# A change to a kernel

A Trainium2 kernel in Tile. Each change is traced through the code before it is run; then its result is given, and at the end why.

## The inputs

From the reference program:

~~~python
D_MODEL = 1024
BATCH = 1
SEQ = 2048
DEPTH = 1
HEAD_DIM = 64
ATTN_WIDTH = D_MODEL // 2
CONV_WIDTH = D_MODEL // 4
POOL_WIDTH = D_MODEL // 4
MIX_WIDTH = ATTN_WIDTH + CONV_WIDTH + POOL_WIDTH
N_Q_HEADS = ATTN_WIDTH // HEAD_DIM
N_KV_HEADS = 2
KV_WIDTH = N_KV_HEADS * HEAD_DIM
CONV_K = 3
POOL_WINDOWS = (2, 4, 8, 16)
POOL_GROUP = POOL_WIDTH // len(POOL_WINDOWS)
IN_WIDTH = ATTN_WIDTH + 2 * KV_WIDTH + 3 * CONV_WIDTH + POOL_WIDTH
D_FF = 4 * D_MODEL
WINDOW = 128
BLOCK = 128
N_BUCKETS = 32
MAX_DISTANCE = 128
EPS = 1e-6
NEG = -1e30
kernel_name = "hymba_style_conv_swa_pool_hybrid"
_drawn_inputs = setup_inputs
def setup_inputs(seed: int = 0) -> dict:
    key = jax.random.key(seed)
    ks = jax.random.split(key, 14)
    f32 = jnp.float32
    nrm = lambda k, shape, s: jax.random.normal(k, shape, f32) * s
    return {
        "x": nrm(ks[0], (BATCH, SEQ, D_MODEL), 1.0),
        "norm1": 1.0 + nrm(ks[1], (DEPTH, D_MODEL), 0.02),
        "w_in": nrm(ks[2], (DEPTH, D_MODEL, IN_WIDTH), D_MODEL ** -0.5),
        "conv_w": nrm(ks[3], (DEPTH, CONV_K, CONV_WIDTH), CONV_K ** -0.5),
        "sinks": nrm(ks[4], (DEPTH, N_Q_HEADS), 0.5),
        "pool_w": nrm(ks[5], (DEPTH, len(POOL_WINDOWS), POOL_GROUP, POOL_GROUP), POOL_GROUP ** -0.5),
        "pool_scale": 1.0 + nrm(ks[6], (DEPTH, POOL_WIDTH), 0.02),
        "w_out": nrm(ks[7], (DEPTH, MIX_WIDTH, D_MODEL), MIX_WIDTH ** -0.5),
        "norm2": 1.0 + nrm(ks[8], (DEPTH, D_MODEL), 0.02),
        "w1": nrm(ks[9], (DEPTH, D_MODEL, D_FF), D_MODEL ** -0.5),
        "w2": nrm(ks[10], (DEPTH, D_FF, D_MODEL), D_FF ** -0.5),
        "rel_bias": nrm(ks[11], (N_BUCKETS, N_Q_HEADS), 0.2),
        "final_norm": 1.0 + nrm(ks[12], (D_MODEL,), 0.02),
    }
def setup_inputs(seed=0):
    import zlib
    import numpy as np
    out = dict(_drawn_inputs(seed))
    spreads = {}
    factors = {'norm1': 3.039,
     'sinks': 64.0,
     'pool_scale': 30.387,
     'norm2': 13.27,
     'rel_bias': 3.468,
     'final_norm': 8.313}
    for name, (base, spread) in spreads.items():
        noise = np.random.default_rng([zlib.crc32(name.encode()), seed]).standard_normal(out[name].shape)
        drawn = base * np.exp(spread * noise) if base else spread * noise
        out[name] = __import__('jax').numpy.asarray(drawn.astype(out[name].dtype))
    for name, factor in factors.items():
        out[name] = (out[name] * factor).astype(out[name].dtype)
    return out
~~~

## The kernel

This version passes the check below. Parts that the changes do not touch are left out, as marked.

~~~python
import math
from contextlib import ExitStack
import numpy as np
import concourse.bass as bass
import concourse.tile as tile
from concourse import mybir
from concourse._compat import with_exitstack
from concourse.masks import make_identity
F32 = mybir.dt.float32
F32R = mybir.dt.float32r
I32 = mybir.dt.int32
AF = mybir.ActivationFunctionType
ALU = mybir.AluOpType
AX = mybir.AxisListType
PSUM = bass.MemoryType.PSUM
DRAM = bass.MemoryType.DRAM
P = 128
D = 1024
KC = D // P
S = 2048
T = 512
NB = S // T
HD = 64
NH = 8
NKV = 2
DFF = 4096
NBUCKET = 32
MAXDIST = 128
WINDOW = 128
EPS = 1e-6
NEG = -1e30
POOL_WINDOWS = (2, 4, 8, 16)
ELEN = 384
OPS = ("B11", "T2", "B21", "T3", "T1", "T4", "B22")
OPS2 = ("B11", "T1", "T2", "T3", "B22", "B21", "T4")
WITH = {"B11": "A11", "B21": "A12", "T2": "S2", "T3": "S3", "T1": "S1", "B22": "S4", "T4": "A22"}
PG1, PG2, PGF = 0, 8, 16
PCW = 24
PPS = 30
PIW = 32
PIC = 34
PSK = PIC + 32
NPAR = PSK + NH
IN_ORDER = (4, 0, 1, 5, 2, 3, 12, 13, 8, 10, 6, 9, 11, 7)
HC = KC // 2
TM, TH = 2 * T, T
NP = S // TM
NQ = DFF // P // 2
RING, LEAD = 6, 5
ON_DVE = ((2, 5), (5,))
SUM_POOL = ("S1", "S2")
FIRST = ((0, 1, 2), (0, 3, 4), (3, 5, 6), (5, 7, 8))
NEARLY = 5
NTAKE = 4
LAST_DVE = range(28, 44, 2)
NKEEP = NQ - RING
def f32(ap):
    return ap.bitcast(F32)
@with_exitstack
def tile_trunk(
    ctx: ExitStack,
    tc: tile.TileContext,
    xT: bass.AP,
    win: bass.AP,
    wout: bass.AP,
    w1: bass.AP,
    w2: bass.AP,
    par: bass.AP,
    rel: bass.AP,
    oneh: bass.AP,
    pw: bass.AP,
    outT: bass.AP,
):
    nc = tc.nc
    pe, act, dve, gp, sp = nc.tensor, nc.scalar, nc.vector, nc.gpsimd, nc.sync
    cst = ctx.enter_context(tc.tile_pool(name="cst", bufs=1, side="left"))
    wp = ctx.enter_context(tc.tile_pool(name="wp", bufs=2, side="left"))
    dr = ctx.enter_context(tc.tile_pool(name="dr", bufs=1, space=DRAM))
    def opened(name, **kw):
        st = ExitStack()
        return st.enter_context(tc.tile_pool(name=name, reuse_waits="tile", **kw)), st
    raw_src, plan, late = [], [], []
    def plan_load(src):
        raw_src.append(src)
        return len(raw_src) - 1
    def halves(t):
        return t[:, : HC * P], t[:, HC * P :]
    for b in range(NB):
        for t in [win[c] for c in IN_ORDER] + [wout[c] for c in range(KC)]:
            plan += [(plan_load(h), None) for h in halves(t)]
    N1 = len(plan)
    ssum, on_dve = {}, {N1 - N1 // NB + i for i in LAST_DVE}
    def groups(p):
        return [[0, 1]] + [[q] for q in range(2, NQ)] if p else [[q] for q in range(NQ)]
    def plan_group(p, qs):
        if p:
            for i, o in enumerate(OPS):
                for q in qs:
                    n = WITH[o]
                    a = {"A11": w1[2 * q][:, : HC * P], "A12": w1[2 * q][:, HC * P :],
                         "A21": w1[2 * q + 1][:, : HC * P], "A22": w1[2 * q + 1][:, HC * P :]}
                    if i in ON_DVE[p]:
                        on_dve.add(len(plan))
                    plan.append((plan_load(a[n] if n in a else ssum[q, n]), None))
            return
        q = qs[0]
        a = dict(zip(("A11", "A12", "A21", "A22"), halves(w1[2 * q]) + halves(w1[2 * q + 1])))
        on_dve.update(len(plan) + i for i in ON_DVE[p])
        at = {n: plan_load(a[n]) for n in ("A11", "A21", "A22", "A12")}
        at["last"] = WITH[OPS[-1]]
        for o in OPS:
            if WITH[o][0] == "S":
                ssum[q, WITH[o]] = dr.tile([P, HC * P], F32, name=f"ss_{q}_{o}")
            plan.append((at, (q, WITH[o])))
    def plan_second(q, n):
        a = {"A11": w2[q, 0, 0], "A12": w2[q, 0, 1], "A21": w2[q, 1, 0], "A22": w2[q, 1, 1]}
        if n in a:
            plan.append((plan_load(a[n]), None))
            return
        x, y, op = {
# ... lines 121 to 123 left out
        if n in ("S1", "S2"):
            ssum[q, "2" + n] = dr.tile([P, HC * P], F32, name=f"st_{q}_{n}")
        r = [plan_load(a[m] if m in a else ssum[q, "2" + m]) for m in (x, y)]
        plan.append((r, (op, ssum.get((q, "2" + n)))))
    for p in range(NP):
        for qs in groups(p):
            plan_group(p, qs)
    N2 = len(plan)
    for o in OPS2:
        for q in range(NQ):
            plan_second(q, WITH[o])
    last_use = {}
    for j, (r, what) in enumerate(plan):
        if what is None:
            last_use[r] = j
        elif j >= N2:
            last_use.update({m: j for m in r})
        else:
# ... lines 142 to 146 left out
    NRAW = 6
    pT = pZ = None
    def w_load():
        i = len(raws)
        if i == len(raw_src):
            return False
        if len(ring) < NRAW or last_use[ring[-NRAW]] < len(parts):
            t = wp.tile([P, HC * P], F32, tag="raw", name=f"wr{i}", bufs=NRAW)
            sp.dma_start(t, raw_src[i])
            raws.append(t)
            ring.append(i)
            return True
        return False
    def raw(i):
        while len(raws) <= i:
            assert w_load()
        return raws[i]
    def w_sum(name, a, b, op, out=None):
        t = wp.tile([P, HC * P], F32, tag="ws", name=f"{name}_{len(parts)}", bufs=4) if out is None else out
        (gp if name in SUM_POOL else dve).tensor_tensor(out=t, in0=a, in1=b, op=op)
        sums[name] = t
    def w_src(j, r, what):
        if what is None:
            return raw(r)
        if j >= N2:
            op, keep = what
            a, b = [raw(m) for m in r]
            t = wp.tile([P, HC * P], F32, tag="ws", name=f"s2_{j}", bufs=4)
            gp.tensor_tensor(out=t, in0=a, in1=b, op=op)
            if keep is not None:
                late.append(lambda: sp.dma_start(keep, t))
            return t
        key, n = what
        if n[0] == "A":
            return raw(r[n])
        if not sums:
            a11, a21, a22 = [raw(r[f"A{i}"]) for i in (11, 21, 22)]
            w_sum("S1", a21, a22, ALU.add)
            w_sum("S2", sums["S1"], a11, ALU.subtract)
            w_sum("S3", a11, a21, ALU.subtract, a21)
        if n == "S4":
# ... lines 188 to 191 left out
    def w_split(eng=None):
        j = len(parts)
        r, what = plan[j]
        src = w_src(j, r, what).rearrange("p (k c) -> p k c", k=HC)
        if j < N2 and what and what[1] == r["last"]:
            sums.clear()
        k = NQ - (len(plan) - j)
        if 0 <= k < NKEEP:
            hi, lo = [pZ.tile([P, HC, P], F32R, tag=f"z{a}{k}", name=f"w{a}{j}") for a in "hl"]
        else:
            hi, lo = [wp.tile([P, HC, P], F32R, tag=f"w{a}", name=f"w{a}{j}", bufs=RING) for a in "hl"]
        if eng is None:
            eng = dve if j in on_dve else gp
        act.copy(hi, src)
        eng.tensor_tensor(out=lo, in0=src, in1=f32(hi), op=ALU.subtract)
        parts.append((hi, lo))
        while w_load():
            pass
    used = [0]
    def w_next(ahead=LEAD):
        i = used[0]
        used[0] += 1
        while len(parts) <= min(i + ahead, len(plan) - 1):
            w_split()
        flush()
        return parts[i]
    def flush():
        while late:
            late.pop(0)()
    def mm3(ps, hi, lo, xh, xl, first, last):
        pe.matmul(ps, hi, xh, start=first, stop=False)
        pe.matmul(ps, hi, xl, start=False, stop=False)
        return pe.matmul(ps, lo, xh, start=False, stop=last)
    prm = cst.tile([P, NPAR], F32, name="prm")
    ident = cst.tile([P, P], F32, name="ident")
    ones = cst.tile([P, 1], F32, name="ones")
    rstd2 = cst.tile([P, S // P], F32, name="rstd2")
    x1s = [dr.tile([P, S], F32, name=f"x1s_{k}") for k in range(KC)]
    x2s = {
        (p, o): dr.tile([P, HC, TH], F32, name=f"x2s_{p}_{o}") for p in range(NP) for o in OPS
    }
    hop = {(o, q): dr.tile([P, NP, TH], F32, name=f"hop_{o}_{q}") for o in OPS for q in range(NQ)}
    esc = dr.tile([NH, P, ELEN], F32, name="esc")
    rows = {a: dr.tile([1, S], F32, name=f"row_{a}") for a in ("n1", "n2")}
    pA, sA = opened("pA", bufs=1, side="right")
    pB, sB = opened("pB", bufs=1, side="left")
    ps_mm, s1 = opened("ps_mm", bufs=3, space=PSUM)
    ps_sc, s2 = opened("ps_sc", bufs=1, space=PSUM)
    ps_tr, s3 = opened("ps_tr", bufs=2, space=PSUM)
    ps_av, s4 = opened("ps_av", bufs=1, space=PSUM)
    def tmp(name):
        return pB.tile([P, T], F32, tag="tmp", name=name, bufs=4)
    def starts(w):
        return [min(o, w - P) for o in range(0, w, P)]
    def rstd_of(acc, r, offs, psp, tag, name):
        n = r.shape[-1]
        ps = psp.tile([P, T], F32, tag=tag, name=f"pst_{name}")
        for j, o in enumerate(offs):
            pe.matmul(ps[:, j : j + 1], acc[:, o : o + P], ones, start=True, stop=True)
        v, y, t = [cst.tile([P, 6], F32, tag=f"n{a}", name=f"n{a}_{name}", bufs=2)[:, :n] for a in "vyt"]
        dve.tensor_scalar(out=t, in0=ps[:, :n], scalar1=EPS, scalar2=None, op0=ALU.add)
        dve.tensor_scalar(out=v, in0=ps[:, :n], scalar1=EPS, scalar2=-0.5, op0=ALU.add, op1=ALU.mult)
        dve.tensor_scalar(
            out=y.bitcast(I32), in0=t.bitcast(I32), scalar1=-0.5, scalar2=1597463007.0,
            op0=ALU.mult, op1=ALU.add,
        )
        for it in range(3):
            dve.tensor_tensor(out=t, in0=y, in1=y, op=ALU.mult)
            dve.tensor_tensor(out=t, in0=t, in1=v, op=ALU.mult)
            dve.scalar_tensor_tensor(
                out=(r if it == 2 else y), in0=t, scalar=1.5, in1=y, op0=ALU.add, op1=ALU.mult
            )
    def row_store(r, a, t0, w, psp, tag, name, t):
        n = r.shape[-1]
        ps = psp.tile([P, T], F32, tag=tag, name=f"pr_{name}")
        pe.transpose(ps[:n, :P], r, ident)
        t = t[:n, :P]
        act.copy(t, ps[:n, :P])
        m, rest = w // P, w % P
        row = rows[a][:, t0 : t0 + w]
        def store():
            sp.dma_start(row[:, : m * P].rearrange("o (n u) -> (o n) u", n=m), t[:m])
            if rest:
                sp.dma_start(row[:, m * P :], t[m : m + 1, P - rest :])
        late.append(store)
    def row_load(out, a, t0):
        w = out.shape[-1]
        sp.dma_start(out, rows[a][:, t0 : t0 + w].to_broadcast([P, w]))
    def bcast(r, w, psp, tag, name):
        ps = psp.tile([P, T], F32, tag=tag, name=f"pbc_{name}")[:, :w]
        for j, o in enumerate(starts(w)):
            a = j * P - o
            pe.matmul(ps[:, j * P : o + P], r[:, j : j + 1].to_broadcast([P, P]), ident[:, a:], start=True, stop=True)
        return ps
    xr, xhl, rbs, nacc = {}, {}, {}, {}
    def norm_load(b, k):
        t = pA.tile([P, T], F32, tag="xr", name=f"xr{b}_{k}", bufs=KC)
        sp.dma_start(t, xT[k * P : (k + 1) * P, b * T : (b + 1) * T])
        xr[b, k] = t
    def norm_square(b, k, eng):
        if k == 0:
            nacc[b] = pB.tile([P, T], F32, tag="acc", name=f"acc{b}")
            act.activation(nacc[b], xr[b, k], AF.Square)
            return
        sq = tmp(f"sq{b}_{k}")
        act.activation(sq, xr[b, k], AF.Square)
        eng.tensor_tensor(out=nacc[b], in0=nacc[b], in1=sq, op=ALU.add)
    nr = {}
    def norm_rstd(b):
        nr[b] = cst.tile([P, 4], F32, tag="nr", name=f"r1_{b}", bufs=2)
        rstd_of(nacc[b], nr[b], starts(T), ps_tr, "tr", f"n1_{b}")
    def norm_bcast(b):
        rbs[b] = pB.tile([P, T], F32, tag="rb", name=f"rb{b}")
        if b == 0:
            act.copy(rbs[b], bcast(nr[b], T, ps_tr, "tr", f"n1_{b}"))
        else:
            row_load(rbs[b], "n1", b * T)
    def norm_apply(b, k):
        if k == 0:
            xhl[b] = (
                pA.tile([P, KC, T], F32R, tag="xh", name=f"xh{b}"), pA.tile([P, KC, T], F32R, tag="xl", name=f"xl{b}")
# ... lines 313 to 325 left out
    bias = pA.tile([P, NH, 2 * P], F32, name="bias")
    oh = pA.tile([P, ELEN], F32, tag="pth", name="oh", bufs=3)
    rl = pA.tile([P, NH], F32, name="rl")
    def load_bias():
        gp.memset(oh, 0.0)
        gp.memset(rl, 1.0)
        act.dma_start(oh[0 : NBUCKET + 1], oneh)
        act.dma_start(rl[0:NBUCKET], rel)
    def build_bias():
        for h in range(NH):
            ps = ps_tr.tile([P, T], F32, tag="tr", name=f"pse{h}")
            pe.matmul(ps[:, :ELEN], rl[:, h : h + 1].to_broadcast([P, P]), oh, start=True, stop=True)
            e = tmp(f"e{h}")[:, :ELEN]
            act.copy(e, ps[:, :ELEN])
            sp.dma_start(esc[h], e)
    def skew_bias():
        full = esc[:]
        skew = bass.AP(full.tensor, full.offset + P - 1, [[ELEN - 1, P], [P * ELEN, NH], [1, 2 * P]])
        sp.dma_start(bias, skew)
    dve.memset(ones, 1.0 / D)
    warm = cst.tile([P, 1], F32, name="warm")
    act.dma_start(prm, par)
    act.activation(warm, ones, AF.Exp)
    for k in range(KC):
        norm_load(0, k)
        if k in (0, 2, 4):
# ... lines 352 to 355 left out
    make_identity(nc, ident)
    for k in range(KC + 2):
        if k < KC:
            norm_apply(0, k)
        if k < 6:
            w_split(dve)
        if k >= 2:
            norm_square(0, k - 2, gp)
    pwh = pA.tile([P, 2, P], F32R, name="pwh")
    pwl = pA.tile([P, 2, P], F32R, name="pwl")
    pwr = pA.tile([P, 2, P], F32, tag="ptl", name="pwr", bufs=3)
    gp.memset(pwr, 0.0)
    def load_pw():
        for g in range(4):
            o = (g % 2) * 64
            sp.dma_start(pwr[o : o + 64, g // 2, o : o + 64], pw[g])
    def build_pw():
        act.copy(pwh, pwr)
        dve.tensor_tensor(out=pwl, in0=pwr, in1=f32(pwh), op=ALU.subtract)
    Kd = pA.tile([P, 4, P + T], F32R, name="Kd")
    VV = pA.tile([P, 5, NKV, P], F32R, name="VV")
    uu = pB.tile([P, 2, 2 + T], F32, name="uu")
    pp = pB.tile([P, 2, 16 + T], F32, name="pp")
    mxh = pB.tile([P, KC, T], F32R, name="mxh")
    mxl = pB.tile([P, KC, T], F32R, name="mxl")
    gp.memset(uu[:, :, 0:2], 0.0)
    gp.memset(pp[:, :, 0:16], 0.0)
    first = {}
    latest = [None]
    def start_first(tiles):
        ws = [(w_next(0), w_next(0)) for _ in tiles]
        xh, xl = xhl[0]
        pss = [ps_mm.tile([P, T], F32, tag="mm", name=f"pj0_{i}") for i in tiles]
        for step in range(KC + 2 * len(tiles) - 2):
            for n, (w, ps) in enumerate(zip(ws, pss)):
                k = step - 2 * n
                if 0 <= k < KC:
                    hi, lo = w[k // HC]
                    mm3(ps, hi[:, k % HC], lo[:, k % HC], xh[:, k], xl[:, k], k == 0, k == KC - 1)
        first.update(zip(tiles, pss))
    def proj(b, i, mid=None, bank=None):
        if b == 0 and i in first:
            ps = first[i]
            flush()
        else:
            xh, xl = xhl[b]
            ps = ps_mm.tile([P, T], F32, tag="mm", name=f"pj{b}_{i}") if bank is None else bank
            for k in range(KC):
                if k % HC == 0:
                    hi, lo = w_next()
                if k == HC and mid:
                    mid()
                latest[0] = mm3(ps, hi[:, k % HC], lo[:, k % HC], xh[:, k], xl[:, k], k == 0, k == KC - 1)
        return ps
    def scaled(b, i, ps):
        if b:
            return ps
        z = pB.tile([P, T], F32, tag="xo", name=f"z{i}", bufs=2)
        dve.tensor_tensor(out=z, in0=ps, in1=rbs[0], op=ALU.mult)
        return z
# ... lines 416 to 431 left out
    def do_v(b, ps):
# ... lines 433 to 437 left out
        pt = ps_tr.tile([P, T], F32, tag="tr", name=f"pvt{b}")
# ... lines 439 to 445 left out
    Q = {}
    def do_q(b, i, ps):
        q = pA.tile([P, 2, T], F32R, tag=f"q{i}", name=f"q{b}_{i}")
        ql = tmp(f"ql{b}_{i}")
        for a in range(2):
            o = a * 64
            act.copy(q[o : o + 64, a], ps[o : o + 64])
            dve.tensor_tensor(
                out=ql[o : o + 64].bitcast(F32R), in0=ps[o : o + 64], in1=f32(q[o : o + 64, a]), op=ALU.subtract
            )
            z = 64 - o
            late.append(lambda o=o, z=z, a=a: sp.dma_start(f32(q[z : z + 64, a]), ql[o : o + 64]))
        Q[b, i] = q
    def att_scores(b, j, g):
        k0 = P if (b == 0 and j == 0) else 0
        n = 2 * P - k0
        sc = ps_sc.tile([P, 4, 2 * P], F32, tag="sc", name=f"sc{b}_{j}_{g}")
# ... lines 463 to 468 left out
        s = pA.tile([P, 4, 2 * P + 1], F32, tag="s", name=f"s{b}_{j}_{g}", bufs=2)
# ... lines 470 to 474 left out
        nm = cst.tile([P, 4], F32, tag="nm", name=f"nm{b}_{j}_{g}", bufs=2)
        den = cst.tile([P, 4], F32, tag="den", name=f"den{b}_{j}_{g}", bufs=2)
        rd = cst.tile([P, 4], F32, tag="rd", name=f"rd{b}_{j}_{g}", bufs=2)
# ... lines 478 to 487 left out
    def att_trans(b, j, g, s):
        pts = []
        for kh in range(1 if (b == 0 and j == 0) else 0, 2):
            ps = ps_tr.tile([P, T], F32, tag="tr", name=f"pt{b}_{j}_{g}_{kh}")
            for m in range(4):
                pe.transpose(ps[:, m * P : (m + 1) * P], s[:, m, kh * P : (kh + 1) * P], ident)
            ph = pA.tile([P, T], F32R, tag="pth", name=f"pth{b}_{j}_{g}_{kh}", bufs=3)
            pl = pA.tile([P, T], F32R, tag="ptl", name=f"ptl{b}_{j}_{g}_{kh}", bufs=3)
            act.copy(ph, ps)
            dve.tensor_tensor(out=pl, in0=ps, in1=f32(ph), op=ALU.subtract)
            pts.append((kh, ph, pl))
        return b, j, g, pts
    def att_av(b, j, g, pts):
        av = ps_av.tile([P, T], F32, tag="av", name=f"av{b}_{j}_{g}")
        for n, (kh, ph, pl) in enumerate(pts):
            pe.matmul(av, VV[:, j + kh, g], ph, start=(n == 0), stop=False)
            pe.matmul(av, VV[:, j + kh, g], pl, start=False, stop=(n == len(pts) - 1))
        return b, j, g, av
    def att_out(b, j, g, av, eng):
        rows, other = slice(g * HD, (g + 1) * HD), slice((1 - g) * HD, (2 - g) * HD)
        o = tmp(f"ao{b}_{j}_{g}")[rows]
        act.copy(o, av[other])
        dve.tensor_tensor(out=o, in0=av[rows], in1=o, op=ALU.add)
        o = o.rearrange("p (m q) -> p m q", m=4)
        hi = mxh[rows, 4:8, j * P : (j + 1) * P]
        lo = mxl[rows, 4:8, j * P : (j + 1) * P]
        act.copy(hi, o)
        eng.tensor_tensor(out=lo, in0=o, in1=f32(hi), op=ALU.subtract)
    ct = {}
    def do_C(b, i, ps):
        ct[i] = tmp(f"ct{b}_{i}")
        act.copy(ct[i], ps)
    def do_hc(b, i, ps):
        if b:
            gp.tensor_copy(uu[:, i, 0:2], uu[:, i, T : T + 2])
        (dve if b else gp).tensor_tensor(out=uu[:, i, 2:], in0=ps, in1=ct[i], op=ALU.mult)
        y = pB.tile([P, T], F32, tag="cy", name=f"cy{b}_{i}", bufs=1)
        w = [prm[:, PCW + 3 * i + n : PCW + 3 * i + n + 1] for n in range(3)]
        act.activation(y, uu[:, i, 2 : 2 + T], AF.Copy, scale=w[2])
        for n in (1, 0):
            dve.scalar_tensor_tensor(
                out=y, in0=uu[:, i, n : n + T], scalar=w[n], in1=y, op0=ALU.mult, op1=ALU.add
            )
        ct["y", i] = y
    def do_B(b, i, ps):
        o = tmp(f"bo{b}_{i}")
        dve.tensor_tensor(out=o, in0=ps, in1=ct["y", i], op=ALU.mult)
        act.copy(mxh[:, 2 + i], o)
        gp.tensor_tensor(out=mxl[:, 2 + i], in0=o, in1=f32(mxh[:, 2 + i]), op=ALU.subtract)
    def do_p(b, i, ps):
# ... lines 538 to 540 left out
        x = pp[:, i]
        def add(o, src, rows, lo, sh, dst0=0):
            gp.tensor_tensor(
                out=o[rows, lo:], in0=src[rows, lo:], in1=src[rows, lo - sh : 16 + T - sh], op=ALU.add
            )
        a = pB.tile([P, 16 + T], F32, tag="ps0", name=f"ps0{b}_{i}", bufs=1)
        c = pB.tile([P, 16 + T], F32, tag="ps1", name=f"ps1{b}_{i}", bufs=1)
# ... lines 548 to 552 left out
        else:
# ... lines 554 to 556 left out
            add(c, a, dn, 16, 8)
        ct["s", i] = ((up, c), (dn, c)) if i == 0 else ((up, a), (dn, c))
    def do_pool(b, i):
        o = tmp(f"po{b}_{i}")
        x = pp[:, i]
        for rows, c in ct["s", i]:
            dve.scalar_tensor_tensor(
                out=o[rows], in0=c[rows, 16:], scalar=prm[rows, PIW + i : PIW + i + 1], in1=x[rows, 16:],
                op0=ALU.mult, op1=ALU.subtract,
            )
            if b == 0:
                ic = prm[rows, PIC + 16 * i : PIC + 16 * i + 16]
                dve.tensor_tensor(out=o[rows, 0:16], in0=c[rows, 16:32], in1=ic, op=ALU.mult)
                dve.tensor_tensor(out=o[rows, 0:16], in0=o[rows, 0:16], in1=x[rows, 16:32], op=ALU.subtract)
        oh = tmp(f"poh{b}_{i}").bitcast(F32R)
        ol = tmp(f"pol{b}_{i}").bitcast(F32R)
        act.copy(oh, o)
        gp.tensor_tensor(out=ol, in0=o, in1=f32(oh), op=ALU.subtract)
        ct["p", i] = (oh, ol)
    def do_pmix(b, i):
        oh, ol = ct["p", i]
        ps = ps_tr.tile([P, T], F32, tag="tr", name=f"ppm{b}_{i}")
        mm3(ps, pwh[:, i], pwl[:, i], oh, ol, True, True)
        sc = prm[:, PPS + i : PPS + i + 1]
        act.activation(mxh[:, i], ps, AF.Copy, scale=sc)
        dve.scalar_tensor_tensor(
            out=mxl[:, i], in0=ps, scalar=sc, in1=f32(mxh[:, i]), op0=ALU.mult, op1=ALU.subtract
        )
    acc2 = {}
    def out_proj(b, c):
        xo = pB.tile([P, T], F32, tag="xo", name=f"xo{b}_{c}", bufs=2)
        ps = ps_mm.tile([P, T], F32, tag="mm", name=f"po{b}_{c}")
        for k in range(KC):
            if k % HC == 0:
                hi, lo = w_next()
            if k == 0:
                sp.dma_start(xo, xT[c * P : (c + 1) * P, b * T : (b + 1) * T])
            mm3(ps, hi[:, k % HC], lo[:, k % HC], mxh[:, k], mxl[:, k], k == 0, k == KC - 1)
        dve.tensor_tensor(out=xo, in0=ps, in1=xo, op=ALU.add)
        late.append(lambda: sp.dma_start(x1s[c][:, b * T : (b + 1) * T], xo))
        if c == 0:
            acc2[b] = cst.tile([P, T], F32, tag="acc2", name=f"acc2_{b}")
            act.activation(acc2[b], xo, AF.Square)
        else:
            sq = tmp(f"sr{b}_{c}")
            act.activation(sq, xo, AF.Square)
            gp.tensor_tensor(out=acc2[b], in0=acc2[b], in1=sq, op=ALU.add)
    rb2, hbs = {}, {}
    pX = None
    def norm2_rstd(b, psp, tag):
        rstd_of(acc2[b], rstd2[:, 4 * b : 4 * b + 4], starts(T), psp, tag, f"n2_{b}")
    def norm2_row(b, psp, tag, t):
        row_store(rstd2[:, 4 * b : 4 * b + 4], "n2", b * T, T, psp, tag, f"n2_{b}", t)
    def norm2_bcast(p):
        rb2[p] = pT.tile([P, TM], F32, tag="rb", name=f"rb2_{p}")
        row_load(rb2[p], "n2", p * TM)
    def norm2_scale(p, m, t):
        dve.scalar_tensor_tensor(
            out=t, in0=t, scalar=prm[:, PG2 + m : PG2 + m + 1], in1=rb2[p], op0=ALU.mult, op1=ALU.mult
        )
    def norm2_read(p, m, t):
        sp.dma_start(t, x1s[m][:, p * TM : (p + 1) * TM])
    def norm2_ops(p, o):
        pool = pH if OPS.index(o) < NEARLY else pI
        hbs[p, o] = [pool.tile([P, HC, TH], F32R, tag=f"h{a}{o}", name=f"h{a}{o}_{p}") for a in "hl"]
    def sub(out, a, b):
        return dve.tensor_tensor(out=out, in0=a, in1=b, op=ALU.subtract)
    def norm2_put(p, k, blk):
        b11, b12, b21, b22 = blk
        def put(o, x):
            late.append(lambda: sp.dma_start(x2s[p, o][:, k], x))
        def plain():
            put("B11", b11)
            put("B21", b21)
            put("B22", b22)
        def sums():
            sub(b11, b12, b11)
            put("T1", b11)
            sub(b12, b22, b12)
            put("T3", b12)
            sub(b22, b22, b11)
            put("T2", b22)
            sub(b21, b21, b22)
            put("T4", b21)
        return plain, sums
    def first_rows():
        rb2[0] = [pB.tile([P, T], F32, tag=t, name=f"rb2_0_{t}") for t in ("rb", "acc")]
        for n in range(2):
            row_load(rb2[0][n], "n2", n * TH)
    first_blk = {}
    def first_blocks(k, step):
        if step == 0:
            first_blk[k] = [pA.tile([P, T], F32, tag="xr", name=f"xb{k}_{n}", bufs=KC) for n in range(4)]
# ... lines 650 to 664 left out
    def first_load(i):
        o, k = OPS[i // HC], i % HC
        if k == 0:
            norm2_ops(0, o)
        taken[i] = pX.tile([P, TH], F32, tag="tt", name=f"xt{i}", bufs=8)
        sp.dma_start(taken[i], x2s[0, o][:, k])
    def first_take(i):
        o, k = OPS[i // HC], i % HC
        hi, lo = hbs[0, o]
        act.copy(hi[:, k], taken[i])
        sub(lo[:, k], taken[i], f32(hi[:, k]))
    units = [(j, g) for g in range(NKV) for j in range(4)]
    evac = {4: do_k, 5: do_v}
    for i in range(4):
        evac[i] = lambda b, ps, i=i: do_q(b, i, ps)
    for i in range(2):
        evac[6 + i] = lambda b, ps, i=i: do_B(b, i, ps)
        evac[8 + i] = lambda b, ps, i=i: do_C(b, i, ps)
        evac[10 + i] = lambda b, ps, i=i: do_hc(b, i, ps)
        evac[12 + i] = lambda b, ps, i=i: do_p(b, i, ps)
    NPRE = 3
    for b in range(NB):
        if b == 0:
            start_first(IN_ORDER[:3])
            load_pw()
            norm_rstd(0)
            build_bias()
            bank = ps_sc.tile([P, 2, T], F32, tag="sc", name="pj0_q")
            first[IN_ORDER[3]] = proj(0, IN_ORDER[3], bank=bank[:, 0])
            norm_bcast(0)
            build_pw()
            skew_bias()
        for i in IN_ORDER[:NPRE]:
            ps = proj(b, i)
            evac[i](b, scaled(b, i, ps))
        if b:
            norm2_rstd(b - 1, ps_tr, "tr")
        st1, st2 = {}, {}
        for n, i in enumerate(IN_ORDER[NPRE:]):
            if n < KC and b + 1 < NB:
                norm_load(b + 1, n)
            def mid(n=n):
                if 2 <= n < 10:
                    st2[n] = att_trans(*st1.pop(n - 2))
            ps = proj(b, i, mid)
            if b and n == 1:
                norm2_row(b - 1, ps_tr, "tr", tmp(f"row2_{b}"))
            if 2 <= n < 10:
                av = att_av(*st2.pop(n))
            evac[i](b, scaled(b, i, ps))
            if 2 <= n < 10:
                att_out(*av, dve if n > 5 else gp)
            if n < 8:
                st1[n] = att_scores(b, *units[n])
            if n == 5:
                do_pool(b, 0)
            elif n == 7:
                do_pool(b, 1)
                do_pmix(b, 0)
            elif n == 9:
                do_pmix(b, 1)
            if 2 <= n < 4 and b + 1 < NB:
                norm_square(b + 1, n - 2, gp)
            if b + 1 == NB:
                with tc.issue_after(latest[0].ins):
                    if n == 0:
                        first_rows()
                    for k, at in enumerate(FIRST):
                        for step in range(3):
                            if n == at[step]:
                                first_blocks(k, step)
        if b + 1 == NB:
            sA.close()
            pH, sH = opened("pH", bufs=1, side="right")
            pX, sX = opened("pX", bufs=1, side="right")
        for c in range(KC):
            if b + 1 < NB:
                if c < 2:
                    for k in range(2 + c * 6 // 2, 2 + (c + 1) * 6 // 2):
                        norm_square(b + 1, k, dve)
                elif c == 2:
                    norm_rstd(b + 1)
                elif c == 3:
                    row_store(nr[b + 1], "n1", (b + 1) * T, T, ps_tr, "tr", f"n1_{b + 1}", tmp(f"row1_{b}"))
                elif c == 4:
                    norm_bcast(b + 1)
                else:
                    for k in {5: (0, 1), 6: (2, 3, 4), 7: (5, 6, 7)}[c]:
                        norm_apply(b + 1, k)
            else:
                per = NEARLY * HC / KC
                if c == 0:
                    for i in range(int(per)):
# ... lines 758 to 769 left out
    psb, t1 = opened("psb", bufs=7, space=PSUM)
    psh, t2 = opened("psh", bufs=1, space=PSUM)
    def um(name):
        return pT.tile([P, TH], F32, tag="u", name=name, bufs=18)
    def vm(name):
        return pT.tile([P, TM], F32, tag="v", name=name, bufs=2)
    def bank(name):
        return psb.tile([P, T], F32, tag="b", name=name)
    def add(out, a, b, eng=dve):
        return eng.tensor_tensor(out=out, in0=b, in1=a, op=ALU.add)
    def norm2_blocks(p, k, step, t={}):
# ... lines 781 to 792 left out
    def norm2_take(p, o):
        norm2_ops(p, o)
        hi, lo = hbs[p, o]
        for k in range(HC):
            t = um(f"xu{p}_{o}_{k}")
            sp.dma_start(t, x2s[p, o][:, k])
            act.copy(hi[:, k], t)
            (gp if k == 3 else dve).tensor_tensor(out=lo[:, k], in0=t, in1=f32(hi[:, k]), op=ALU.subtract)
    def mlp1(p, q):
        def prod(o):
            hi, lo = w_next()
            xh, xl = hbs[p, o]
            b = bank(f"b{o}_{p}_{q}")
            for k in range(HC):
                mm3(b, hi[:, k], lo[:, k], xh[:, k], xl[:, k], k == 0, k == HC - 1)
            return b
        def put(o, t):
            late.append(lambda: sp.dma_start(hop[o, q][:, p], t))
        def square(out, t, src):
            act.activation(t, src, AF.Relu)
            act.activation(out, t, AF.Square)
# ... lines 814 to 830 left out
        b = prod("T1")
        h22 = um(f"h22_{p}_{q}")
        add(h22, h21, b)
        add(u, u, b)
# ... lines 835 to 843 left out
        add(u, u, b)
        s1, s2, s3, s4 = [um(f"{n}_{p}_{q}") for n in ("s1", "s2", "s3", "s4")]
        h12 = psh.tile([P, TH], F32, tag="h", name=f"h12_{p}_{q}")
        square(h12, u, u)
# ... lines 848 to 855 left out
        yield
    ev = {}
    def on(key, f, *a):
        ev.setdefault(key, []).append(lambda: f(*a))
    for o in OPS[NEARLY:]:
        norm2_take(0, o)
    on((0, 0, 2), norm2_rstd, NB - 1, psb, "b")
    on((0, 1, 4), lambda: norm2_row(NB - 1, psb, "b", um("row2")))
    on((0, 3, 0), norm2_bcast, 1)
    for k in range(HC):
        on((0, 4 + 2 * k, 0), norm2_blocks, 1, k, 0)
        on((0, 4 + 2 * k, 4), norm2_blocks, 1, k, 1)
        on((0, 5 + 2 * k, 1), norm2_blocks, 1, k, 2)
    for i, o in enumerate(OPS):
        on((0, NQ - 1, min(2 * i, 6)) if i < NTAKE else (1, 0, i - NTAKE), norm2_take, 1, o)
    def run(key):
        for f in ev.get(key, ()):
            f()
    for p in range(NP):
        for qs in groups(p):
            tiles = [mlp1(p, q) for q in qs]
            for i in range(len(OPS)):
                for q, t in zip(qs, tiles):
                    next(t)
                    run((p, q, i))
    flush()
    for st in (sT, sI, sH):
        st.close()
    pG, sG = opened("pG", bufs=1, side="right")
    pY, sY = opened("pY", bufs=1, side="right")
    pZ, sZ = opened("pZ", bufs=1, side="left")
    y = {(p, c): pY.tile([P, HC, TH], F32, tag=f"y{c}{p}", name=f"y{c}_{p}") for p in range(NP) for c in (11, 12, 21, 22)}
    def place(p, c):
        return c // 10 - 1, p * TM + (c % 10 - 1) * TH
    def x_load(t, p, c, j):
        m, a = place(p, c)
        sp.dma_start(t[:, j], x1s[2 * j + m][:, a : a + TH])
    stage = {}
    def x_stage(p, c):
        stage[p, c] = pG.tile([P, HC, TH], F32, tag="xs", name=f"xs{c}_{p}", bufs=1)
        for j in range(HC):
            x_load(stage[p, c], p, c, j)
    def y_add(p, c, b):
        add(y[p, c], y[p, c], y[p, b] if b in (11, 12, 21, 22) else stage[p, c])
# ... lines 900 to 905 left out
    def b_load():
        o, q, ps, cs = steps[len(braw)]
        n, w = ps.stop - ps.start, cs.stop - cs.start
        t = pG.tile([P, NP, TH], F32, tag="br", name=f"br{len(braw)}", bufs=4)[:, :n, :w]
        mark["sp"] = sp.dma_start(t, hop[o, q][:, ps, cs])
        braw.append(t)
    def b_split():
        i = len(bparts)
        src = braw[i]
        _, n, w = src.shape
        hi, lo = [
            pG.tile([P, NP, TH], F32R, tag=f"b{a}", name=f"b{a}{i}", bufs=3)[:, :n, :w] for a in "hl"
        ]
        mark["act"] = act.copy(hi, src)
        mark["dve"] = sub(lo, src, f32(hi))
        bparts.append((hi, lo))
    def b_next(i):
        while len(braw) <= min(i + 3, len(steps) - 1):
            b_load()
        while len(bparts) <= min(i + 2, len(steps) - 1):
            b_split()
        return bparts[i]
    acc3, r3, rb3 = {}, {}, {}
    def y_of(p, f, n, cs):
        return y[p, (11, 12, 21, 22)[2 * (f % 2) + n]][:, f // 2, cs]
    def final_square(p, n, f, cs, first):
        if first:
            acc3[p, n] = pG.tile([P, TH], F32, tag="acc", name=f"acc3_{p}_{n}", bufs=3)
            act.activation(acc3[p, n][:, cs], y_of(p, f, n, cs), AF.Square)
            return
        w = cs.stop - cs.start
        sq = pG.tile([P, TH], F32, tag="sq", name=f"sq_{p}_{n}_{f}_{cs.start}", bufs=2)[:, :w]
        act.activation(sq, y_of(p, f, n, cs), AF.Square)
        add(acc3[p, n][:, cs], acc3[p, n][:, cs], sq, gp)
    def final_rstd(p, n, cs):
        w = cs.stop - cs.start
        offs = starts(w)
        r = cst.tile([P, 6], F32, tag="nr3", name=f"r3_{p}_{n}_{cs.start}", bufs=2)[:, : len(offs)]
        rstd_of(acc3[p, n][:, cs], r, offs, psb, "b", f"n3_{p}_{n}_{cs.start}")
        r3[p, n, cs.start] = r
    def final_bcast(p, n, cs):
        w = cs.stop - cs.start
        rb3[p, n, cs.start] = bcast(r3[p, n, cs.start], w, psb, "b", f"n3_{p}_{n}_{cs.start}")
    def final_mul(p, n, f, cs):
        t = y_of(p, f, n, cs)
        dve.scalar_tensor_tensor(
            out=t, in0=t, scalar=prm[:, PGF + f : PGF + f + 1], in1=rb3[p, n, cs.start], op0=ALU.mult, op1=ALU.mult
        )
        a = p * TM + n * TH
        late.append(lambda: sp.dma_start(outT[f * P : (f + 1) * P, a + cs.start : a + cs.stop], t))
    ev = {}
    full = slice(0, TH)
    S0, S1, S2, S3, S4, S5, SA, SB, SC, SE = [i * NQ for i in range(10)]
    for p in range(NP):
        for j in range(HC):
            on(S0 + 4 + 2 * j + p, x_load, y[p, 11], p, 11, j)
            on(S0 + 5 + 2 * j + p, x_load, y[p, 22], p, 22, j)
        on(S1 + 1 + p, y_add, p, 11, 21)
        on(S2 + 1 + p, y_add, p, 22, 12)
        on(S3 + 1 + p, y_add, p, 12, 21)
        on(S3 + 3 + 5 * p, x_stage, p, 12)
        on(S3 + 6 + 5 * p, y_add, p, 12, 0)
        on(S4 + 1 + p, y_add, p, 22, 21)
        on(S4 + 3 + 5 * p, x_stage, p, 21)
        on(S4 + 6 + 5 * p, y_add, p, 21, 0)
        for f in range(KC):
            on(S5 + 1 + p + f // 4 * 3 + f % 4 * 3, final_square, p, 1, f, full, f == 0)
            g = SA + 1 + p * 7
            on(g + 3 + f // 2, final_mul, p, 1, f, full)
        on(g, final_rstd, p, 1, full)
        on(g + 2, final_bcast, p, 1, full)
        for j in range(HC):
            on(SA + 8 + p * 4 + j, final_square, p, 0, 2 * j, full, j == 0)
    for a, s, p, w in ((0, SB, 0, TH), (0, SC, 1, TH // 2)):
        cs = slice(a, a + w)
        for j in range(HC):
            on(s, final_square, p, 0, 2 * j + 1, cs, False)
        on(s + 2, final_rstd, p, 0, cs)
        on(s + 4, final_bcast, p, 0, cs)
        for f in range(KC):
            on(s + 5 + f, final_mul, p, 0, f, cs)
    def evac(o, p, j, cs, ps):
        t = {"B11": 21, "T1": 12, "T2": 21, "T3": 21, "B22": 12, "B21": 11, "T4": 21}[o]
        t = y[p, t][:, j, cs]
        if o in ("B11", "T1"):
            (act.copy if j % 2 else dve.tensor_copy)(t, ps)
        else:
            add(t, t, ps)
    kept, ps = {}, {}
    for i, (o, q, pp_, cs) in enumerate(steps):
# ... lines 996 to 1005 left out
        for j in range(HC):
            for n, p in enumerate(passes):
                if q == 0:
                    if len(ps) % 8 == 7 and len(passes) == NP:
                        ps[p, j] = psh.tile([P, T], F32, tag="h", name=f"o{i}_{p}_{j}")[:, :w]
                    else:
                        ps[p, j] = bank(f"o{i}_{p}_{j}")[:, :w]
                mm3(ps[p, j], hi[:, j], lo[:, j], xh[:, n], xl[:, n], q == 0, q == NQ - 1)
        if q == NQ - 1:
            for j in range(HC):
                for p in passes:
                    evac(o, p, j, cs, ps[p, j])
            ps = {}
        with ExitStack() as order:
            for ins in mark.values():
                order.enter_context(tc.issue_after(ins.ins))
            run(i)
    cs = slice(TH // 2, TH)
    for j in range(HC):
        final_square(1, 0, 2 * j + 1, cs, False)
    final_rstd(1, 0, cs)
    final_bcast(1, 0, cs)
    for f in range(KC):
        final_mul(1, 0, f, cs)
        flush()
    for st in (t2, t1, sZ, sY, sG):
        st.close()
def _one_hot():
    oh = np.zeros((NBUCKET + 1, ELEN), np.float32)
    half = NBUCKET // 2
    for n in range(ELEN):
        dist = 2 * P - 1 - n
        if 0 <= dist < WINDOW:
            d = dist
            if dist >= half:
                d = half + int(math.log(dist / half) / math.log(MAXDIST / half) * (NBUCKET - half))
            oh[min(d, NBUCKET - 1), n] = 1.0
        else:
            oh[NBUCKET, n] = NEG
    return oh
def _params(norm1, norm2, final_norm, conv_w, pool_scale, sinks):
    par = np.zeros((P, NPAR), np.float32)
    for col, g in ((PG1, norm1[0]), (PG2, norm2[0]), (PGF, final_norm)):
        par[:, col : col + KC] = g.reshape(KC, P).T
    par[:, PCW : PCW + 6] = conv_w[0].reshape(3, 2, P).transpose(2, 1, 0).reshape(P, 6)
    par[:, PPS : PPS + 2] = pool_scale[0].reshape(2, P).T
    par[:, PSK : PSK + NH] = sinks[0]
    for i in range(2):
        for a in range(2):
            w = POOL_WINDOWS[2 * i + a]
            rows = slice(64 * a, 64 * a + 64)
            par[rows, PIW + i] = 1.0 / w
            par[rows, PIC + 16 * i : PIC + 16 * i + 16] = 1.0 / np.minimum(np.arange(16) + 1, w)
    return par
def _col_tiles(w):
    r, c = w.shape
    return w.reshape(r // P, P, c // P, P).transpose(2, 1, 0, 3).reshape(c // P, P, r)
_OUT = ("out_0_dram", (D, S), "float32")
def kernel(**inputs):
# ... lines 1065 to 1071 left out
    host = {
        "xT": a["x"][0].T,
        "win": _col_tiles(a["w_in"][0]),
        "wout": _col_tiles(wo),
        "w1": _col_tiles(a["w1"][0]),
        "w2": w2.reshape(NQ, 2, 2, P, HC * P),
        "par": _params(a["norm1"], a["norm2"], a["final_norm"], a["conv_w"], a["pool_scale"], a["sinks"]),
        "rel": a["rel_bias"],
        "oneh": _one_hot(),
        "pw": a["pool_w"][0],
    }
    nc = _bacc.Bacc("TRN2", target_bir_lowering=False, num_devices=1, dynamic_dma_scratch_size=2048)
    arrays, args = {}, []
    for name, v in host.items():
        v = np.ascontiguousarray(v)
        arrays[f"in_{name}_dram"] = v
        args.append(nc.dram_tensor(f"in_{name}_dram", v.shape, mybir.dt.from_np(v.dtype), kind="ExternalInput").ap())
    args.append(nc.dram_tensor(_OUT[0], _OUT[1], F32, kind="ExternalOutput").ap())
    with tile.TileContext(nc, schedule_with_timeline_sim=True) as tc:
        tile_trunk(tc, *args)
    r = _run(nc, [arrays], core_ids=[0])
    return np.ascontiguousarray(r.results[0][_OUT[0]].T)[None]
~~~

## The check

Each version is built for the chip and then run in the instruction-level simulator with its race detector on. The run must end, and the outputs must be finite and agree with the reference within bounds. A version can fail by a data race, a semaphore race, a deadlock, NaN or inf, wrong values, a read of memory that it has not written, or a refusal by the build. The simulator fills memory that was never written with NaN and refuses most reads of bytes that still belong to an earlier tile. Tile gives a tile its slot at its first write; tiles of one tag take their slots in the order in which the code first writes them, while other ready work may be reordered; a deadlock over slots is found when the kernel is built.

## Change 1, to the kernel above

~~~diff
--- before.py
+++ after.py
@@ -85,9 +85,13 @@
         return len(raw_src) - 1
     def halves(t):
         return t[:, : HC * P], t[:, HC * P :]
+    wx = dr.tile([P, KC, 2 * P], F32, name="wx")
     for b in range(NB):
-        for t in [win[c] for c in IN_ORDER] + [wout[c] for c in range(KC)]:
-            plan += [(plan_load(h), None) for h in halves(t)]
+        for c in IN_ORDER:
+            plan += [(plan_load(h), None) for h in halves(win[c])]
+        for c in range(KC):
+            h0, h1 = halves(wout[c])
+            plan += [(plan_load([wx[:, c], h0[:, 2 * P :]]), None), (plan_load(h1), None)]
     N1 = len(plan)
     ssum, on_dve = {}, {N1 - N1 // NB + i for i in LAST_DVE}
     def groups(p):
@@ -152,7 +156,13 @@
             return False
         if len(ring) < NRAW or last_use[ring[-NRAW]] < len(parts):
             t = wp.tile([P, HC * P], F32, tag="raw", name=f"wr{i}", bufs=NRAW)
-            sp.dma_start(t, raw_src[i])
+            if isinstance(raw_src[i], list):
+                a = 0
+                for src in raw_src[i]:
+                    sp.dma_start(t[:, a : a + src.shape[-1]], src)
+                    a += src.shape[-1]
+            else:
+                sp.dma_start(t, raw_src[i])
             raws.append(t)
             ring.append(i)
             return True
@@ -243,11 +253,13 @@
         return pB.tile([P, T], F32, tag="tmp", name=name, bufs=4)
     def starts(w):
         return [min(o, w - P) for o in range(0, w, P)]
-    def rstd_of(acc, r, offs, psp, tag, name):
+    def rstd_of(accs, r, offs, psp, tag, name):
         n = r.shape[-1]
         ps = psp.tile([P, T], F32, tag=tag, name=f"pst_{name}")
+        accs = accs if isinstance(accs, list) else [accs]
         for j, o in enumerate(offs):
-            pe.matmul(ps[:, j : j + 1], acc[:, o : o + P], ones, start=True, stop=True)
+            for i, acc in enumerate(accs):
+                pe.matmul(ps[:, j : j + 1], acc[:, o : o + P], ones, start=i == 0, stop=i == len(accs) - 1)
         v, y, t = [cst.tile([P, 6], F32, tag=f"n{a}", name=f"n{a}_{name}", bufs=2)[:, :n] for a in "vyt"]
         dve.tensor_scalar(out=t, in0=ps[:, :n], scalar1=EPS, scalar2=None, op0=ALU.add)
         dve.tensor_scalar(out=v, in0=ps[:, :n], scalar1=EPS, scalar2=-0.5, op0=ALU.add, op1=ALU.mult)
@@ -361,17 +373,29 @@
             w_split(dve)
         if k >= 2:
             norm_square(0, k - 2, gp)
-    pwh = pA.tile([P, 2, P], F32R, name="pwh")
-    pwl = pA.tile([P, 2, P], F32R, name="pwl")
     pwr = pA.tile([P, 2, P], F32, tag="ptl", name="pwr", bufs=3)
     gp.memset(pwr, 0.0)
     def load_pw():
         for g in range(4):
             o = (g % 2) * 64
             sp.dma_start(pwr[o : o + 64, g // 2, o : o + 64], pw[g])
-    def build_pw():
-        act.copy(pwh, pwr)
-        dve.tensor_tensor(out=pwl, in0=pwr, in1=f32(pwh), op=ALU.subtract)
+    def load_rows():
+        for i, m in enumerate((mxh, mxl)):
+            sp.dma_start(
+                f32(m[:, 2:4]).rearrange("p a (c n) -> p (a c) n", n=P),
+                wout.rearrange("c p r -> p c r")[:, :, i * P : (i + 1) * P],
+            )
+    def build_rows():
+        for i, m in enumerate((mxh, mxl)):
+            act.activation(pwr[:, i], pwr[:, i], AF.Copy, scale=prm[:, PPS + i : PPS + i + 1])
+            t = pA.tile([P, 2 * T], F32, tag="s", name=f"wx{i}", bufs=2)
+            for a in range(2):
+                ps = ps_tr.tile([P, T], F32, tag="tr", name=f"pwx{i}_{a}")
+                pe.matmul(ps, pwr[:, i], f32(m[:, 2 + a]), start=True, stop=True)
+                act.copy(t[:, a * T : (a + 1) * T], ps)
+            late.append(
+                lambda i=i, t=t: sp.dma_start(wx[:, :, i * P : (i + 1) * P], t.rearrange("p (c n) -> p c n", n=P))
+            )
     Kd = pA.tile([P, 4, P + T], F32R, name="Kd")
     VV = pA.tile([P, 5, NKV, P], F32R, name="VV")
     uu = pB.tile([P, 2, 2 + T], F32, name="uu")
@@ -568,20 +592,8 @@
                 ic = prm[rows, PIC + 16 * i : PIC + 16 * i + 16]
                 dve.tensor_tensor(out=o[rows, 0:16], in0=c[rows, 16:32], in1=ic, op=ALU.mult)
                 dve.tensor_tensor(out=o[rows, 0:16], in0=o[rows, 0:16], in1=x[rows, 16:32], op=ALU.subtract)
-        oh = tmp(f"poh{b}_{i}").bitcast(F32R)
-        ol = tmp(f"pol{b}_{i}").bitcast(F32R)
-        act.copy(oh, o)
-        gp.tensor_tensor(out=ol, in0=o, in1=f32(oh), op=ALU.subtract)
-        ct["p", i] = (oh, ol)
-    def do_pmix(b, i):
-        oh, ol = ct["p", i]
-        ps = ps_tr.tile([P, T], F32, tag="tr", name=f"ppm{b}_{i}")
-        mm3(ps, pwh[:, i], pwl[:, i], oh, ol, True, True)
-        sc = prm[:, PPS + i : PPS + i + 1]
-        act.activation(mxh[:, i], ps, AF.Copy, scale=sc)
-        dve.scalar_tensor_tensor(
-            out=mxl[:, i], in0=ps, scalar=sc, in1=f32(mxh[:, i]), op0=ALU.mult, op1=ALU.subtract
-        )
+        act.copy(mxh[:, i], o)
+        gp.tensor_tensor(out=mxl[:, i], in0=o, in1=f32(mxh[:, i]), op=ALU.subtract)
     acc2 = {}
     def out_proj(b, c):
         xo = pB.tile([P, T], F32, tag="xo", name=f"xo{b}_{c}", bufs=2)
@@ -692,7 +704,6 @@
             bank = ps_sc.tile([P, 2, T], F32, tag="sc", name="pj0_q")
             first[IN_ORDER[3]] = proj(0, IN_ORDER[3], bank=bank[:, 0])
             norm_bcast(0)
-            build_pw()
             skew_bias()
         for i in IN_ORDER[:NPRE]:
             ps = proj(b, i)
@@ -720,9 +731,10 @@
                 do_pool(b, 0)
             elif n == 7:
                 do_pool(b, 1)
-                do_pmix(b, 0)
-            elif n == 9:
-                do_pmix(b, 1)
+            if b == 0 and n == 0:
+                load_rows()
+            if b == 0 and n == 3:
+                build_rows()
             if 2 <= n < 4 and b + 1 < NB:
                 norm_square(b + 1, n - 2, gp)
             if b + 1 == NB:
@@ -859,9 +871,9 @@
         ev.setdefault(key, []).append(lambda: f(*a))
     for o in OPS[NEARLY:]:
         norm2_take(0, o)
-    on((0, 0, 2), norm2_rstd, NB - 1, psb, "b")
-    on((0, 1, 4), lambda: norm2_row(NB - 1, psb, "b", um("row2")))
-    on((0, 3, 0), norm2_bcast, 1)
+    on((0, 1, 2), norm2_rstd, NB - 1, psb, "b")
+    on((0, 2, 4), lambda: norm2_row(NB - 1, psb, "b", um("row2")))
+    on((0, 3, 2), norm2_bcast, 1)
     for k in range(HC):
         on((0, 4 + 2 * k, 0), norm2_blocks, 1, k, 0)
         on((0, 4 + 2 * k, 4), norm2_blocks, 1, k, 1)
@@ -941,18 +953,19 @@
         w = cs.stop - cs.start
         offs = starts(w)
         r = cst.tile([P, 6], F32, tag="nr3", name=f"r3_{p}_{n}_{cs.start}", bufs=2)[:, : len(offs)]
-        rstd_of(acc3[p, n][:, cs], r, offs, psb, "b", f"n3_{p}_{n}_{cs.start}")
+        a = acc3[p, n]
+        rstd_of([a[0][:, cs]] + a[1:] if isinstance(a, list) else a[:, cs], r, offs, psb, "b", f"n3_{p}_{n}_{cs.start}")
         r3[p, n, cs.start] = r
     def final_bcast(p, n, cs):
         w = cs.stop - cs.start
         rb3[p, n, cs.start] = bcast(r3[p, n, cs.start], w, psb, "b", f"n3_{p}_{n}_{cs.start}")
-    def final_mul(p, n, f, cs):
+    def final_mul(p, n, f, cs, eng=sp):
         t = y_of(p, f, n, cs)
         dve.scalar_tensor_tensor(
             out=t, in0=t, scalar=prm[:, PGF + f : PGF + f + 1], in1=rb3[p, n, cs.start], op0=ALU.mult, op1=ALU.mult
         )
         a = p * TM + n * TH
-        late.append(lambda: sp.dma_start(outT[f * P : (f + 1) * P, a + cs.start : a + cs.stop], t))
+        late.append(lambda: eng.dma_start(outT[f * P : (f + 1) * P, a + cs.start : a + cs.stop], t))
     ev = {}
     full = slice(0, TH)
     S0, S1, S2, S3, S4, S5, SA, SB, SC, SE = [i * NQ for i in range(10)]
@@ -1021,12 +1034,18 @@
                 order.enter_context(tc.issue_after(ins.ins))
             run(i)
     cs = slice(TH // 2, TH)
+    w = TH // 2
+    acc3[1, 0] = [acc3[1, 0]]
     for j in range(HC):
-        final_square(1, 0, 2 * j + 1, cs, False)
+        if j % 2 == 0:
+            sq = pG.tile([P, TH], F32, tag="sq", name=f"sql_{j}", bufs=2)
+        t = sq[:, j % 2 * w : j % 2 * w + w]
+        act.activation(t, y_of(1, 2 * j + 1, 0, cs), AF.Square)
+        acc3[1, 0].append(t)
     final_rstd(1, 0, cs)
     final_bcast(1, 0, cs)
     for f in range(KC):
-        final_mul(1, 0, f, cs)
+        final_mul(1, 0, f, cs, act if f % 2 else sp)
         flush()
     for st in (t2, t1, sZ, sY, sG):
         st.close()
@@ -1078,7 +1097,7 @@
         "par": _params(a["norm1"], a["norm2"], a["final_norm"], a["conv_w"], a["pool_scale"], a["sinks"]),
         "rel": a["rel_bias"],
         "oneh": _one_hot(),
-        "pw": a["pool_w"][0],
+        "pw": a["pool_w"][0].transpose(0, 2, 1),
     }
     nc = _bacc.Bacc("TRN2", target_bir_lowering=False, num_devices=1, dynamic_dma_scratch_size=2048)
     arrays, args = {}, []
~~~

### Trace

1. Hunks, in order.
   - `wx`, a DRAM tile [128, 8, 256], is added. The first half of each `wout` load becomes the list `[wx[:, c], h0[:, 2 * P :]]`.
   - `w_load` issues one DMA per list element into the `raw` tile.
   - `rstd_of` takes a list and accumulates its members in one PSUM column.
   - `pwh`, `pwl` and `build_pw` go. `load_rows` fills `mxh[:, 2:4]` and `mxl[:, 2:4]`. `build_rows` uses tag `s` (pA, 2 slots), tag `tr` (PSUM, 2 slots) and `pwr` (tag `ptl`, 3 slots).
   - `do_pool` writes `mxh[:, i]` and `mxl[:, i]` itself; `do_pmix` goes.
   - The calls: `load_rows` at b=0, n=0; `build_rows` at b=0, n=3.
   - The norm2 events of the MLP move to (0,1,2), (0,2,4) and (0,3,2).
   - `final_mul` gets a queue argument. The tail puts squares in `sq` slices and a list.
   - Host `pw` is transposed.

2. Is the folded algebra right? Formerly mix[m,t] = scale[m] · Σk pw[k,m] o[k,t], and the projection summed wo[m,n] mix[m,t]. The fold needs wx[k,n] = Σm pw[k,m] scale[m] wo[m,n]. The host transpose makes `pwr[m, k]` = pw[k,m]. `scale=prm[:, PPS + i ...]` is per partition m, and the matmul contracts over m with `pwr[:, i]` stationary. It yields the required [k, n]. The blocks per group sit at (o, o), so the transpose stays inside a block. The algebra closes.

3. Do the layouts agree? `f32(m[:, 2:4])` has 2×512 floats, viewed as [128, 8, 128], and receives column tile c at slot c. `m[:, 2 + a]` is then c = 4a to 4a+3, 512 fp32, one bank of output. `t[:, a * T ...]` keeps c·128+n, and the store puts it in `wx[:, c, i*128+n]`. A load gives columns 0–255 from `wx[:, c]` and 256–511 from `h0[:, 2 * P :]`. These match `hi[:, k]` for k = 0..3.

4. Is `wx` read before its store is issued? Block 0 has 28 input parts, so its first `wx` raw is index 28. Raw r is issued when r−6 < len(parts), so raw 28 needs 23 parts. `start_first` uses parts 0–5, and the banked `proj` takes 6 and 7, which makes 13 parts. n=0 is already in `first`; n=1 makes 15, n=2 makes 17, n=3 makes 19. At n=4 the first `w_next` (i=14) makes 20 parts and then flushes the store. Raw 28 comes at i=17, after it in code. This order closes.

5. Do the staging rows in `mxh[:, 2:4]` survive until they are used? Positions after the first three of IN_ORDER are n0=5, n1=2, n2=3, n3=12, n4=13, n5=8, n6=10, n7=6. The first `do_B` (tile 6) is at n=7. `build_rows` reads at n=3, and `att_out` writes only `4:8`. The first `do_pool` writes `mxh[:, 0]` at n=5. Nothing overlaps earlier.

6. Does `pwr`, now live until n=3, starve tag `ptl` (3 slots)? `att_trans` at n=2 handles unit (0,0) in block 0, with one `pl`. At n=3 it makes two. The first is released by `att_av` at n=2. At n=3 the live ones are `pwr` plus two, so 3 of 3. No blockage here.

7. Can the two `wx{i}` tiles get slots of tag `s`, which has 2? The competing tiles are `s{b}_{j}_{g}` from `att_scores`. The loop does, in code order: `mid` inside `proj` (`att_trans(*st1.pop(n - 2))` for n ≥ 2), then `att_scores` for n, then `build_rows` at n=3. Calling the score tiles s0, s1, ...:
   - n=0: s0 in one slot. n=1: s1 in the other.
   - n=2: `mid` transposes s0, which frees it; s2 takes that slot.
   - n=3: `mid` transposes s1; s3 takes that slot.
   - then `build_rows`: `wx0` is first written by `act.copy(t[:, a * T : (a + 1) * T], ps)`, while s2 and s3 hold both slots.
   
   s2 is read by `att_trans` only in the `mid` of n=4, and s3 at n=5. The return line of `att_scores` is among the omitted ones, but `att_trans(b, j, g, s)` unpacks it and reads `s[:, m, kh * P ...]`, the shape of that tile.

8. Could the scheduler bring the n=4 transposes forward and free s2 first? They write a `pt...` tile by `pe.transpose(ps[...], s[...], ident)` with tag `tr`, two slots. Tiles of one tag are first written in code order: pwx0_0, pwx0_1, pwx1_0, pwx1_1, then the n=4 `pt` tiles.
   - pwx0_0 and pwx0_1 are matmuls needing only `pwr` and the staged rows. They take both `tr` slots.
   - Each is released only by its `act.copy` into `t`, that is `wx0`.
   - `wx0` waits for the slot of s2.
   - s2 is released by transposes into a `tr` tile that follows pwx1_1.
   - pwx1_0 cannot be written until a `tr` slot is free.
   
   The ring is closed: wx0 → s2 → `pt` tile → `tr` slot → copy into wx0. No other ready work opens it, since both tags are ordered. The passing loop had no such ring, because each new s tile followed a `mid` that retired the one two back. The added tiles have no such retirement before them. Even with more `tr` space for the first pair, `wx0` precedes s4 in tag order and s2 would still be held behind pwx1_1.

9. Does the size of `wx{i}` matter? It is 1024 floats against 4·257 = 1028 of the s tile, so no growth; only the slot count binds.

10. Remaining places, briefly. In `rstd_of` each column's group opens and finishes before the next column starts. The Trainium skill's PSUM page says that `first_mm` clears bits, not data, so the earlier columns keep their sums. In the tail `sq` slices are 256 wide, matching `starts(256)` = 0, 128, and two tiles (j=0 and j=2) fill 2 slots, each having room. `y_of(1, 2 * j + 1, 0, cs)` follows its signature (p, f, n, cs). `act.dma_start` is a legal issuing queue. The moved norm2 row store at (0,2,4) precedes the broadcast load at (0,3,2), with a flush by `w_next` in between.

11. Weighing: the fold, layouts, `wx` ordering and tail hold on the printed lines. The circular wait over tags `s` and `tr` in `build_rows` at n=3 does not depend on timing. It should be found when the kernel is built, before any value is computed. The forecast is a deadlock over slots, with the small reservation that the tail of `att_scores` is unprinted.

Verdict before the run: it deadlocks (chance of passing: 5 in 100).

### Result

The version deadlocked.

~~~text
DeadlockException: Deadlock detected!
Tile xr2_0_2172 (needed by I-2173, InstDMACopy from kernel.py::301) is waiting for a slot of tag 'xr' of pool 'pA' (bufs=8); all of that tag's slots are held by xr1_0_690, xr1_1_729, xr1_2_798, xr1_3_888, xr1_4_1006, xr1_5_1106, xr1_6_1209, xr1_7_1295.
Tile wx0_988 (needed by I-991, InstTensorCopy from kernel.py::395) is waiting for a slot of tag 's' of pool 'pA' (bufs=2); all of that tag's slots are held by s0_2_0_873, s0_3_0_974.
Tile pwx1_0_997 (needed by I-998, InstMatmult from kernel.py::394) is waiting for a slot of tag 'tr' of pool 'ps_tr' (bufs=2); all of that tag's slots are held by pwx0_0_989, pwx0_1_992.
Tile ps10_1_1074 (needed by I-1076, InstTensorTensor from kernel.py::567) is waiting for a slot of tag 'ps1' of pool 'pB' (bufs=1); all of that tag's slots are held by ps10_0_956.
Tile sc0_1_1_1178 (needed by I-1179, InstMatmult from kernel.py::491) is waiting for a slot of tag 'sc' of pool 'ps_sc' (bufs=1); all of that tag's slots are held by sc0_0_1_1084.
Tile z6_1358 (needed by I-1359, InstTensorTensor from kernel.py::438) is waiting for a slot of tag 'xo' of pool 'pB' (bufs=2); all of that tag's slots are held by z10_1261, z8_1169.
Tile pj0_7_1543 (needed by I-1550, InstMatmult from kernel.py::232) is waiting for a slot of tag 'mm' of pool 'ps_mm' (bufs=3); all of that tag's slots are held by pj0_11_1470, pj0_6_1297, pj0_9_1400.
If the tiles on a line above must be live at the same time, raise bufs= for their tag or give some of them another tag.
  line 1109, in kernel: with tile.TileContext(nc, schedule_with_timeline_sim=True) as tc:
~~~

## Why change 1 failed

Another version passed the same check. Against the failing version:

~~~diff
--- before.py
+++ after.py
@@ -379,19 +379,22 @@
         for g in range(4):
             o = (g % 2) * 64
             sp.dma_start(pwr[o : o + 64, g // 2, o : o + 64], pw[g])
+    rowt = {}
     def load_rows():
-        for i, m in enumerate((mxh, mxl)):
-            sp.dma_start(
-                f32(m[:, 2:4]).rearrange("p a (c n) -> p (a c) n", n=P),
-                wout.rearrange("c p r -> p c r")[:, :, i * P : (i + 1) * P],
-            )
+        for i in range(2):
+            for a in range(2):
+                rowt[i, a] = pA.tile([P, T], F32, tag="xr", name=f"wr{i}_{a}", bufs=KC)
+                sp.dma_start(
+                    rowt[i, a].rearrange("p (c n) -> p c n", n=P),
+                    wout.rearrange("c p r -> p c r")[:, a * HC : (a + 1) * HC, i * P : (i + 1) * P],
+                )
     def build_rows():
-        for i, m in enumerate((mxh, mxl)):
+        for i in range(2):
             act.activation(pwr[:, i], pwr[:, i], AF.Copy, scale=prm[:, PPS + i : PPS + i + 1])
             t = pA.tile([P, 2 * T], F32, tag="s", name=f"wx{i}", bufs=2)
             for a in range(2):
                 ps = ps_tr.tile([P, T], F32, tag="tr", name=f"pwx{i}_{a}")
-                pe.matmul(ps, pwr[:, i], f32(m[:, 2 + a]), start=True, stop=True)
+                pe.matmul(ps, pwr[:, i], rowt[i, a], start=True, stop=True)
                 act.copy(t[:, a * T : (a + 1) * T], ps)
             late.append(
                 lambda i=i, t=t: sp.dma_start(wx[:, :, i * P : (i + 1) * P], t.rearrange("p (c n) -> p c n", n=P))
@@ -705,11 +708,14 @@
             first[IN_ORDER[3]] = proj(0, IN_ORDER[3], bank=bank[:, 0])
             norm_bcast(0)
             skew_bias()
+            load_rows()
         for i in IN_ORDER[:NPRE]:
             ps = proj(b, i)
             evac[i](b, scaled(b, i, ps))
         if b:
             norm2_rstd(b - 1, ps_tr, "tr")
+        else:
+            build_rows()
         st1, st2 = {}, {}
         for n, i in enumerate(IN_ORDER[NPRE:]):
             if n < KC and b + 1 < NB:
@@ -731,10 +737,6 @@
                 do_pool(b, 0)
             elif n == 7:
                 do_pool(b, 1)
-            if b == 0 and n == 0:
-                load_rows()
-            if b == 0 and n == 3:
-                build_rows()
             if 2 <= n < 4 and b + 1 < NB:
                 norm_square(b + 1, n - 2, gp)
             if b + 1 == NB:
~~~

The message names the pair directly. `wx0` waits for tag `s`, whose two slots are held by `s0_2_0` and `s0_3_0`. `pwx1_0` waits for tag `tr`, whose two slots are held by `pwx0_0` and `pwx0_1`.

`build_rows()` is called at `n == 3`, after `att_scores` of n=2 and n=3, so both `s` slots are full. The two `pwx0` matmuls fill `tr`. They are released by `act.copy(t[:, a * T : (a + 1) * T], ps)`, which needs a slot for `wx0`. That slot comes free once `att_trans` has read `s0_2_0` in the `mid` of n=4, but its `pe.transpose` output is a `tr` tile that is first written after `pwx1_0` and `pwx1_1`. The circle is closed. Deciding rule, from the check: tiles of one tag are first written in code order, so the later transposes cannot go first. The other lines of the message are likely consequences.

The repair calls `build_rows()` before the loop, where no score tile exists, and deletes the call at n=3. `wx0` and `wx1` take the two free `s` slots. Their stores sit in `late` and are flushed by `proj` at n=0, before the first `att_scores`. That is a cure by order, with `bufs` unchanged. In the earlier passing kernel each new score tile followed a `mid` that had retired the one two back.

On a chip. The build stops while the instructions are being ordered, so no program exists and nothing reaches a chip.

The trace in hindsight. The forecast was right. Step 8 decided it, on the slot count of step 7. The message confirms both: the holders are exactly the score tiles of n=2 and n=3, and both `pwx0` tiles.

One side claim of step 8 is false: "Even with more `tr` space for the first pair" s2 "would still be held behind pwx1_1". `pwx1_0` and `pwx1_1` need only `tr` slots, the scaled `pwr` and the staged rows in `mxl`. With a fifth slot an n=4 transpose could be written as well, and the ring would open (not run).

Recounts agree: 13 parts before the loop, raw 28 at 23 parts, 1024 against 1028 floats. The doubt about the unprinted end of `att_scores` is settled by the named holders. The build stopped before running, so steps 2 to 5 and 10 are not tested by this result.

To carry over. When a change inserts tiles of existing tags into a software-pipelined loop, list which earlier tiles hold each tag at that point, and check that their releasing reads do not need a slot of another tag that the inserted tiles fill first.
